# A change to a kernel

A Trainium2 kernel in raw Bass. Each change is traced through the code before it is run; then its result is given, and at the end why.

## The inputs

From the reference program:

~~~python
D_MODEL = 2048
BATCH = 1
SEQ = 256
DEPTH = 1
GRID_W = 64
CTX_LEN = 256
D_MIX = D_MODEL
D_ATTN = D_MIX // 2
D_RWKV = D_MIX - D_ATTN
HEAD_DIM = 64
N_HEADS_A = D_ATTN // HEAD_DIM
N_KV_HEADS = 4
GQA_GROUP = N_HEADS_A // N_KV_HEADS
WINDOW = 128
BLOCK = 128
BAND = BLOCK + 2 * WINDOW
ROPE_BASE = 10000.0
RWKV_HEAD = 64
N_HEADS_R = D_RWKV // RWKV_HEAD
D_DECAY_LORA = max(32, int(round(1.8 * D_RWKV ** 0.5 / 32)) * 32)
D_AAA_LORA = max(32, int(round(1.8 * D_RWKV ** 0.5 / 32)) * 32)
D_GATE_LORA = max(32, int(round(0.6 * D_RWKV ** 0.8 / 32)) * 32)
D_FF = -(-(8 * D_MODEL) // (3 * 256)) * 256
NORM_EPS = 1e-6
LNX_EPS = 64e-5
MASK_VALUE = -1e30
ATTN_SPLITS = (D_ATTN, N_KV_HEADS * HEAD_DIM, N_KV_HEADS * HEAD_DIM)
RWKV_SPLITS = (D_RWKV, D_RWKV, D_RWKV, D_DECAY_LORA, D_DECAY_LORA, D_AAA_LORA, D_AAA_LORA, D_GATE_LORA)
D_IN_ATTN = sum(ATTN_SPLITS)
D_IN_RWKV = sum(RWKV_SPLITS)
D_IN = D_IN_ATTN + D_IN_RWKV
F32 = jnp.float32
DEPTH_2 = 2
def setup_inputs(seed=0):
    out = dict(first_inputs(seed))
    for name, value in second_inputs(seed + 1).items():
        if name != "x":
            out[name + "_2"] = value
    return out
def setup_inputs(seed=0):
    import zlib
    import numpy as np
    out = dict(_drawn_inputs(seed))
    spreads = {}
    factors = {'attn_sink': 8.0,
     'k_a': 4.019,
     'lnx_g': 7.203,
     'lnx_b': 8.0,
     'norm_b_2': 8.0,
     'mem_norm_g_2': 8.0,
     'kv_norm_g_2': 8.0,
     'final_norm_g_2': 2.727}
    for name, (base, spread) in spreads.items():
        noise = np.random.default_rng([zlib.crc32(name.encode()), seed]).standard_normal(out[name].shape)
        drawn = base * np.exp(spread * noise) if base else spread * noise
        out[name] = jnp.asarray(drawn.astype(out[name].dtype))
    for name, factor in factors.items():
        out[name] = (out[name] * factor).astype(out[name].dtype)
    return out
~~~

## The kernel

This version passes the check below. Parts that the changes do not touch are left out, as marked.

~~~python
import itertools
from collections import Counter
from contextlib import ExitStack
import numpy as np
import concourse.bass as bass
from concourse import mybir
F32 = mybir.dt.float32
F32R = mybir.dt.float32r
ALU = mybir.AluOpType
ACT = mybir.ActivationFunctionType
AX = mybir.AxisListType
MUL, ADD, SUB, MAX = ALU.mult, ALU.add, ALU.subtract, ALU.max
T = 256
NRAW = 6
NW = 4
AHEAD = 3
NEG = -1e30
# ... lines 18 to 25 stand in the diff
    + ["silu_s", "silu_v", "part_s", "ada_end", "mod_v"]
    + ["sq_s", "sum_mm", "mean_v", "root_s", "rms_v"]
# ... lines 28 to 34 left out
    + ["mh_mm", "mh_s", "mh_v", "rh_mm", "rh_s", "rh_v", "rh_g", "dh_mm", "dh_s", "dh_v"]
)
# ... lines 37 to 51 stand in the diff
        names += [*itertools.islice(modulation, before), ("w_k", 0, kg)]
    for name, nts, beside in BESIDE:
        for w in [(name, nt, kg) for nt in nts for kg in range(4)]:
# ... lines 55 to 61 left out
    def in_turns(name_a, a, name_b, b):
        names.extend(t for kg in range(4) for t in ((name_a, a, kg), (name_b, b, kg)))
    for k0, k1 in ((0, 4), (4, 8), (8, 11)):
# ... lines 65 to 72 stand in the diff
    for h in range(1, 4):
        add("w_in_a", [24 + h, 28 + h])
    for p in range(4):
        add("w_in_a", [p, 4 + p, 8 + 2 * p, 16 + 2 * p, 9 + 2 * p, 17 + 2 * p])
    def begun(name):
# ... lines 78 to 84 left out
    for p in range(8):
        add("w_in_b", [p, 8 + p, 16 + p])
        add("w_kv", [p, 16 + p, 32 + p, 8 + p, 24 + p, 40 + p])
        add("w_in_b", [24 + p])
# ... lines 89 to 95 stand in the diff
TILES = weight_stream()
GATE = next(t.j for t in TILES if t.name == "w_out")
RWKV_DONE = 4
def run_all(*gens):
    live = list(gens)
    while live:
        for g in list(live):
            for _ in range(g[1]):
                if next(g[0], "end") == "end":
                    live.remove(g)
                    break
# ... lines 107 to 114 left out
def rest(g):
    for _ in g:
        pass
# ... lines 118 to 123 left out
def limited(g, n):
    for _ in range(n):
        if next(g, "end") == "end":
            return
        yield
def chain(*gens):
    for g in gens:
        yield from g
# ... lines 132 to 148 left out
class Program:
    own_sem = None
    end_sem = None
    def __init__(self, mem, io, out, sems, table, e=None):
        self.A, self.io, self.out, self.sems, self.table = mem.__getitem__, io, out, sems, table
        self.e, self.live = (e, True) if e is not None else (Silent(), False)
        self.seen, self.count, self.i, self.split, self.gate, self.g = {}, Counter(), 0, 0, GATE, 0
# ... lines 156 to 158 left out
    def sig(self, name, key, by=1):
        self.count[name] += by
        if self.live:
            assert self.table[name, key] == self.count[name], (name, key)
        else:
            assert (name, key) not in self.table, (name, key)
            self.table[name, key] = self.count[name]
        return self.sems[name]
    def wait_ge(self, name, key):
        if not self.live:
            return
        v = self.table[name, key]
        if v > self.seen.get(name, 0):
            self.seen[name] = v
            self.e.wait_ge(self.sems[name], v)
    def own(self):
        return self.sig(self.own_sem, self.count[self.own_sem])
    def wait_own(self):
        if self.count[self.own_sem]:
            self.wait_ge(self.own_sem, self.count[self.own_sem] - 1)
# ... lines 179 to 187 left out
    def bank(self, b, name, key):
        pass
# ... lines 190 to 195 left out
    def cst(self, name, n):
        o = COLS[name]
        return self.cs[:, o:o + n]
    def names(self):
        A = self.A
# ... lines 201 to 204 left out
        self.xt, self.mix, self.mod, self.sc, self.sc16 = A("x"), A("mix"), A("mod"), A("sc"), A("sc16")
        self.gs, self.cols, self.phc = A("gs"), A("cols"), A("phc")
# ... lines 207 to 212 left out
        wk = A("work")
        self.work4 = [wk[:, 1024 * i:1024 * i + 1024].rearrange("p (c n) -> p c n", c=4) for i in range(7)]
# ... lines 215 to 220 stand in the diff
        self.gd = wk[:, 7168:7680].rearrange("p (c n) -> p c n", c=2)
        self.kT, self.qT, self.rT = A("xk"), A("hb_q"), A("hb_r")
        self.ts, self.ts_rem = self.cst("ts", 56), A("tsr")
# ... lines 224 to 228 left out
        self.parts = [wk[:, 7168 + 256 * i:7424 + 256 * i] for i in range(2)]
# ... lines 230 to 256 left out
        self.cos2, self.sin2 = self.phc[:, 0:256], self.phc[:, 256:512]
    def schedule(self):
# ... lines 259 to 267 stand in the diff
        both = [(fb, 0, "B", 128 * fb, "both", 0) for fb in range(2)]
        xonly = self.xonly
# ... lines 270 to 285 stand in the diff
        run_all((dense, 1), (limited(attention, 20), 1), (self.key_norms(), 1))
        self.rwkv_lora()
# ... lines 288 to 296 left out
        self.f2 = self.fence()
        self.reload_x()
# ... lines 299 to 310 stand in the diff
                rest(self.gemm("ffn2", n, range(k0, k1), self.halved("B", "HB"), "v2",
                               lambda j, n=n, part=part: self.ev_x(j, n, 5, 4 if part == 2 else None), kbase=k0))
# ... lines 313 to 328 left out
        self.norm_in_place(1, 7)
        self.end()
# ... lines 331 to 339 stand in the diff
    def squares(self, r):
        yield from range(6)
    def next_tile(self, name, nt, kg):
        i = self.i
        self.i += 1
        t = TILES[i]
        assert (t.name, t.nt, t.kg) == (name, nt, kg), (t.name, t.nt, t.kg, name, nt, kg)
        self.split_ahead(i)
        return t
# ... lines 349 to 353 left out
    def split_tile(self, t):
        pass
    def raw_of(self, t):
# ... lines 357 to 377 stand in the diff
        return 6 if R < 2 else 2 + R % 2 if R < 10 else 7
# ... lines 379 to 389 stand in the diff
        pool = 2 if self.ada_active else 4
        self.g = -(-self.g // nb) * nb
        job = Job((name, nt, kbase), [(self.g + b) % pool for b in range(nb)], outs[0][2][0] == "W")
        self.g += nb
        for b, at in enumerate(job.banks):
            self.bank(at, "ev_" + frees[0], (job.key, b if frees[1:] else 0))
        begun = set()
        kgs = list(kgs)
        for at, kg in enumerate(kgs):
# ... lines 399 to 416 left out
        for lay in range(2):
# ... lines 418 to 420 left out
    def dense(self):
        self.ada_active = True
        last = []
# ... lines 424 to 445 left out
    normed = attn = no_steps
# ... lines 447 to 514 left out
        for _ in range(2):
# ... lines 516 to 519 left out
        for _ in adv:
# ... lines 521 to 561 left out
        self.gate = len(TILES)
# ... lines 563 to 584 left out
        for i, _ in enumerate(g):
# ... lines 586 to 615 left out
    def pipeline(self, groups, ratio, normed, later=iter(())):
        heads = None
        for tiles, after in groups:
# ... lines 619 to 627 left out
    def pipeline_tight(self, groups):
        before = None
        for tiles, after in groups:
# ... lines 631 to 639 left out
            before = after([m for m, _ in made])
# ... lines 641 to 697 left out
        for _ in range(2):
# ... lines 699 to 718 left out
class Tensor(Program):
# ... lines 720 to 723 left out
    def bank(self, b, name, key):
        if b in self.leaves:
            self.wait_ge(*self.leaves[b])
        self.leaves[b] = (name, key)
# ... lines 728 to 734 left out
    def squares(self, r):
        yield
        self.bank(6, "mean_v", r)
        for q in range(4):
            self.wait_ge("sq_s", (r, q))
            for c in range(4):
                m = self.e.matmul(self.X(2)[:, 0:T], self.ones, self.work4[q][:, c, :], start=(q == 0 and c == 0), stop=(q == 3 and c == 3))
            m.then_inc(self.sig("sum_mm", (r, q)), 1)
            yield
        yield
    def normed(self, k, r, dst):
        shift = k in SHIFTED
        for c in range(16):
            self.ready[dst, c] = ("n_lo_v" if shift or c % 2 == 0 else "n_lo_g", (k, c))
            yield
# ... lines 750 to 758 stand in the diff
            k = 4 * t.kg + g
            m = self.e.matmul(self.G(b)[32 * g:32 * g + 32, 0:256], self.sc16[:, 32 * k:32 * k + 32], raw[:, g, :],
                              start=(t.kg == 0), stop=(t.kg == 3), skip_group_check=True)
        m.then_inc(self.sig("ada_mm", t.a), 1)
    def ada_sum(self, nt):
        self.wait_ge("part_s", nt)
        part = self.part(nt)
        for fb in range(2):
            m = self.e.matmul(self.G(self.ada_bank(nt))[:, 256 + 2 * fb:258 + 2 * fb], part[:, 128 * fb:128 * fb + 128], self.cst("sel", 2),
                              start=True, stop=True, skip_group_check=True)
        m.then_inc(self.sig("ada_end", nt), 1)
    def products(self, t, job, outs, w, kg, begun, final):
        hi, lo = (v.rearrange("p (c n) -> p c n", c=4) for v in self.hi_lo(t))
        self.wait_ge("hi", t.n)
        self.wait_ge("lo_g" if t.n % 2 else "lo_v", t.n)
        for kc in range(4):
            for n, (bi, off, kind, c0, acts, tb) in enumerate(outs):
# ... lines 776 to 778 left out
                if acts == "both":
                    self.wait_ge(*self.ready["HA", k])
                    self.wait_ge(*self.ready["HB", k])
# ... lines 782 to 869 left out
    def key_norms(self):
        squares = self.A("sq2")
# ... lines 872 to 882 left out
        squares = self.A("sq")
# ... lines 884 to 1179 left out
        at = lambda m: self.ring[m % len(self.ring)]
# ... lines 1181 to 1213 left out
class Scalar(Program):
    own_sem, end_sem = "own_s", "end_s"
    def act(self, out, in_, func, **kw):
        return self.e.activation(out, in_, func, **kw)
# ... lines 1218 to 1226 left out
    def squares(self, r):
        src = (self.m32, self.mix[:, 0:16, :], self.xt)[r]
        for q in range(4):
            if r:
                self.wait_ge(("ld_ctx", "ld_x")[r - 1], 3)
                self.wait_ge("sum_mm", (r - 1, q))
            else:
                self.wait_ge(f"ld_mem{q}", 0)
            self.act(self.work4[q], src[:, 4 * q:4 * q + 4, :], ACT.Square).then_inc(self.sig("sq_s", (r, q)), 1)
            yield
        yield
        self.root(r)
        yield
# ... lines 1240 to 1242 left out
    def normed(self, k, r, dst):
        hi = self.acts[dst][0]
        if k == 6:
            self.wait_fence(self.f6)
        for c in range(16):
            self.wait_ge("n_tmp", (k, c))
            if c == 0 and dst in self.used:
                self.wait_ge("mm", self.used[dst])
            tmp = self.norm_tm(k, c)[0]
            if k in SHIFTED:
                a = self.act(hi[:, c, :], tmp, ACT.Identity, bias=self.shift(k)[:, c:c + 1])
            else:
                a = self.act(hi[:, c, :], tmp, ACT.Copy)
# ... lines 1256 to 1265 stand in the diff
        self.wait_ge(f"raw{t.j % NRAW}", t.j)
        if t.n >= NW:
            self.wait_ge("mm", t.n - NW)
        if t.j >= GATE:
            self.wait_fence(self.f1)
        self.act(hi, self.raw_of(t), ACT.Copy).then_inc(self.sig("hi", t.n), 1)
    def ev_mem(self, job, m):
        self.wait_ge("mm", job.n)
# ... lines 1274 to 1279 left out
    def ev_shift2(self, job, dst, c, f):
        self.wait_ge("mm", job.n)
        self.wait_ge("gain_v", "ts")
        for fb in range(2):
            self.act(dst[:, c + fb, :], self.G(job.banks[fb]), ACT.Copy,
                     scale=self.ts_rem[:, f + fb:f + fb + 1]).then_inc(self.sig("own_part", (job.key, fb)), 1)
    def rope_raw(self, R, bank, off, w, scale, key):
        if R >= 4:
            self.wait_ge("rope_v", (R - 4, "add"))
        self.act(self.tm[R % 4], self.G(bank)[:, off:off + w], ACT.Copy, scale=scale).then_inc(self.sig("ev_s", key), 1)
    def ev_kA(self, job):
        self.wait_ge("mm", job.n)
# ... lines 1292 to 1295 left out
    def ev_vA(self, job):
        self.wait_ge("mm", job.n)
# ... lines 1298 to 1300 left out
    def ev_q(self, job, n):
        self.wait_ge("mm", job.n)
# ... lines 1303 to 1305 left out
    def ev_r(self, job, n):
        self.wait_ge("mm", job.n)
        self.wait_fence(self.hb_free)
        for fb in range(2):
            f = 2 * n + fb
            self.act(self.rT[:, f, :], self.G(job.banks[0])[:, 256 * fb:256 * fb + 256], ACT.Copy,
# ... lines 1312 to 1318 stand in the diff
        for fb in range(2):
            self.wait_ge("ev_v", (job.key, fb - 1))
            self.act(self.gd[:, fb, :], self.gd[:, fb, :], ACT.Tanh, scale=0.5).then_inc(self.sig("own_part", (job.key, "t", fb)), 1)
    def attn(self):
# ... lines 1323 to 1329 left out
        def soft(j):
            c, p, k = j // 2, self.pbuf[j % 2], 8 * (j % 8)
            self.wait_ge("at_v", (j, "nm"))
            for half in range(2):
                self.act(p[:, half, :], p[:, half, :], ACT.Exp, bias=self.cols[:, k + 2 + half:k + 3 + half],
                         accum_out=self.cols[:, k + 4 + half:k + 5 + half]).then_inc(self.sig("at_s", (j, half, "e")), 1)
# ... lines 1336 to 1344 left out
        def result(j):
            c, qb = divmod(j, 2)
            if qb:
                self.wait_ge("at_mm", (j, "o"))
                self.act(self.mix[:, c, :], self.X(3)[:, 0:256], ACT.Copy).then_inc(self.sig("at_s", (c, "out")), 1)
# ... lines 1350 to 1362 left out
                context(j + 2)
            yield
# ... lines 1365 to 1370 stand in the diff
        self.wait_ge("rope_v", (9, "add"))
        for i, (dst, name) in enumerate((("rwc", "rwkv_c"), ("wup", "w_up"), ("w0r", "w0"))):
# ... lines 1373 to 1378 stand in the diff
        self.act(to_b[:, 0], b[:, 0, :, ::-1], ACT.Tanh).then_inc(self.sig("kk_s", "lora1"), 1)
        self.act(to_f[:, 1], f[:, 1], ACT.Copy).then_inc(self.sig("kk_s", "lora2"), 1)
# ... lines 1381 to 1383 left out
    def key_norms(self):
        self.wait_fence(self.hb_free)
        for c in range(8):
            if c >= 2:
                self.wait_ge("kk_mm", c - 2)
            self.act(self.A("sq2")[:, c % 2, :], self.kT[:, c, :], ACT.Square, scale=self.cst("k_k", 8)[:, c:c + 1]).then_inc(self.sig("kk_s", ("sq", c)), 1)
# ... lines 1390 to 1392 left out
        flat = inverse.rearrange("p b c h -> p (b c h)")
        self.wait_ge("kk_v", "max")
        self.act(flat, flat, ACT.Sqrt).then_inc(self.sig("kk_s", "rt"), 1)
        yield
    def key_scales(self):
        inverse = self.A("inv")
        self.wait_ge("mm", self.used["HA"])
        for c in range(8):
            self.wait_ge("kk_v", "rc")
            self.act(self.A("sq")[:, c, :].rearrange("p (b h n) -> p b h n", b=4, h=2),
                     inverse[:, :, c, :].unsqueeze(3).to_broadcast([128, 4, 2, 64]), ACT.Copy).then_inc(self.sig("kk_s", ("wide", c)), 1)
# ... lines 1404 to 1412 left out
    def bonus_a(self, c, k):
# ... lines 1414 to 1416 left out
        for d in range(2):
            at = 32 + 8 * d + c
            self.act(self.th[:, c % 2, d, :], self.ps[:, k + d, 0:256], ACT.Tanh, bias=self.cols[:, at:at + 1],
                     scale=0.5).then_inc(self.sig("out_s", (c, "th" if d else "th0")), 1)
# ... lines 1421 to 1423 left out
        self.act(rk, rk, ACT.Identity, scale=self.cols[:, 16 + c:17 + c], bias=self.cols[:, 24 + c:25 + c]).then_inc(self.sig("out_s", (c, "rk1")), 1)
# ... lines 1425 to 1435 left out
        self.act(lw, lw, ACT.Tanh, scale=0.5).then_inc(self.sig("pre_s", (n, "lw0")), 1)
        self.wait_ge("pre_s", (n, "lw0"))
        self.act(lw, lw, ACT.Identity, scale=-0.5 * DECAY, bias=self.A("hk")[:, 16:17]).then_inc(self.sig("pre_s", (n, "lw")), 1)
# ... lines 1439 to 1444 left out
        self.act(t, t, ACT.Tanh, scale=0.5).then_inc(self.sig("pre_s", (n, "t")), 1)
# ... lines 1446 to 1496 left out
    def split_mix(self, key, dst, c, n, src):
# ... lines 1498 to 1501 left out
        else:
            for last in self.used_before.values():
                self.wait_ge("mm", last)
            b = key[0] == "w_out_b"
            if key[1] >= 4:
                self.wait_ge("mh_v", (7 if b else 3, "mix"))
            elif b:
                self.wait_ge("dh_v", (4 * key[1] + 3, "mix"))
            else:
                self.wait_ge("rh_g", 2 * key[1] + 1)
        self.act(self.acts[dst][0][:, c:c + n, :], self.mix[:, src:src + n, :], ACT.Copy).then_inc(self.sig("sp_hi", key), 1)
# ... lines 1513 to 1518 stand in the diff
        if n >= 3:
# ... lines 1520 to 1524 left out
    def glu_gate(self, job, j):
# ... lines 1526 to 1528 left out
        self.wait_ge("mm", job.n)
        self.act(s[:, 2:4, :], self.low(job), ACT.Copy).then_inc(self.sig("glu_s", (j, "a")), 1)
        self.wait_ge("ev_v", (job.key, 0))
        self.act(s[:, 0:2, :], s[:, 2:4, :], ACT.Tanh, scale=0.5).then_inc(self.sig("glu_s", (j, "th")), 1)
    def swiglu(self, job, j, pos):
        s = self.work4[j % 4]
        self.wait_ge("mm", job.n)
# ... lines 1536 to 1538 left out
        if "HB" in self.used:
            self.wait_ge("mm", self.used["HB"])
        self.act(self.acts["HB"][0][:, pos:pos + 2, :], s[:, 2:4, :], ACT.Copy).then_inc(self.sig("glu_hi", j), 1)
# ... lines 1542 to 1549 left out
        at = 8 * lay + n
# ... lines 1551 to 1553 left out
    def finish_on(self, kind, job, m):
        dst = self.ring[m % len(self.ring)]
# ... lines 1556 to 1562 left out
        else:
            for c in range(2):
                R = self.ropes + c
# ... lines 1566 to 1569 left out
    def mem_head(self, h, mk, mv, mq, mg, ch):
# ... lines 1571 to 1580 left out
        for qb in range(2):
            pq = p[:, 256 * qb:256 * qb + 256]
            self.act(pq, pq, ACT.Exp, bias=self.cols[:, k + 2 + qb:k + 3 + qb], scale=1.0 / 16,
                     accum_out=self.cols[:, k + 4 + qb:k + 5 + qb]).then_inc(self.sig("mh_s", (h, qb, "e")), 1)
# ... lines 1585 to 1609 left out
    def dil_head(self, ms, c, h, last):
        for qb in range(2):
# ... lines 1612 to 1616 left out
            self.act(p, p, ACT.Exp, bias=self.cols[:, k + 1:k + 2], scale=128 ** -0.5,
                     accum_out=self.cols[:, k + 2:k + 3]).then_inc(self.sig("dh_s", (u, "e")), 1)
# ... lines 1619 to 1628 left out
class Vector(Program):
    own_sem, end_sem = "own_v", "end_v"
    def tt(self, out, a, b, op):
        return self.e.tensor_tensor(out, a, b, op)
    def stt(self, *a):
        return self.e.scalar_tensor_tensor(*a)
# ... lines 1635 to 1649 left out
    def squares(self, r):
        yield from range(5)
        self.inverse_root(r, self.X(2), (r, 3))
        yield
# ... lines 1654 to 1661 left out
    def normed(self, k, r, dst):
        gain = {0: self.cst("mem_g", 16), 1: self.gs[:, 16:32], 2: self.gs[:, 0:16], 3: self.gs[:, 0:16], 4: self.cst("norm_a", 16),
                5: self.cst("norm_b", 16), 6: self.cst("kv_g", 16)}[k]
        src = {0: self.m32, 1: self.mix}.get(k, self.xt)
        if k == 3:
            self.wait_ge("mod_v", 39)
            self.stt(self.gs[:, 0:16], self.mods[:, 4, 0, :], 1.0, self.cst("norm2", 16), ADD, MUL).then_inc(self.sig("gain_v", "g2"), 1)
            self.wait_ge("gain_v", "g2")
        if k == 1 or k == 2:
            self.wait_ge("gain_v", "g1")
        self.wait_ge("rms_v", r)
        for c in range(16):
            tmp, later = self.norm_tm(k, c)
            if c >= later:
                self.wait_ge("n_hi", (k, c - later))
                self.wait_lo(k, c - later)
            elif k == 6:
                self.wait_ge("n_lo_v", (5, 14))
                self.wait_ge("n_lo_g", (5, 15))
            if k > 2:
                self.wait_x(c)
            self.stt(tmp, src[:, c, :], gain[:, c:c + 1], self.rst[r % 2], MUL, MUL).then_inc(self.sig("n_tmp", (k, c)), 1)
            if c:
                self.norm_lo(k, dst, c - 1)
            yield
        self.norm_lo(k, dst, 15)
        yield
    def norm_lo(self, k, dst, c):
        tmp, hi, lo = self.norm_tm(k, c)[0], self.acts[dst][0][:, c, :].bitcast(F32), self.acts[dst][1][:, c, :]
        if k in SHIFTED:
            self.wait_ge("n_hi", (k, c))
            self.stt(lo, tmp, self.shift(k)[:, c:c + 1], hi, ADD, SUB).then_inc(self.sig("n_lo_v", (k, c)), 1)
        elif c % 2 == 0:
            self.wait_ge("n_hi", (k, c))
            self.tt(lo, tmp, hi, SUB).then_inc(self.sig("n_lo_v", (k, c)), 1)
    def wait_lo(self, k, c):
        self.wait_ge("n_lo_v" if k in SHIFTED or c % 2 == 0 else "n_lo_g", (k, c))
# ... lines 1699 to 1706 stand in the diff
        b = self.cst("ada_b", 96)[:, 2 * nt:2 * nt + 2].unsqueeze(2).to_broadcast([128, 2, 2])
        self.wait_ge("ada_end", nt)
        self.tt(dst, src, b, ADD).then_inc(self.sig("mod_v", nt), 1)
    def split_tile(self, t):
        if t.n % 2 == 0:
            hi, lo = self.hi_lo(t)
            self.wait_ge(f"raw{t.j % NRAW}", t.j)
            self.wait_ge("hi", t.n)
            self.tt(lo, self.raw_of(t), hi.bitcast(F32), SUB).then_inc(self.sig("lo_v", t.n), 1)
    def modulation(self):
        self.wait_ge("mod_v", 15)
        for t, at in ((0, 0), (1, 16)):
            self.stt(self.gs[:, at:at + 16], self.mods[:, 1, t, :], 1.0, self.cst("norm1", 16), ADD, MUL).then_inc(
# ... lines 1720 to 1737 left out
    def rope_rest(self, R, dst, sin):
        raw = self.tm[R % 4]
# ... lines 1740 to 1764 left out
    def attn(self):
        negative = self.gs[:, 16:32]
        def scores(j):
            c, qb = divmod(j, 2)
            p, k = self.pbuf[j % 2], 8 * (j % 8)
            mx, nm, es = self.cols[:, k:k + 2], self.cols[:, k + 2:k + 4], self.cols[:, k + 6:k + 8]
# ... lines 1771 to 1805 left out
    def rwkv_begin(self):
        cols = self.cols
# ... lines 1808 to 2000 left out
        for fb, part, key in parts:
# ... lines 2002 to 2035 left out
        dst = self.ring[m % len(self.ring)]
# ... lines 2037 to 2060 left out
        mx, nm, rs = (self.cols[:, k + i:k + i + 1] for i in range(3))
        self.e.tensor_reduce(mx, p, AX.X, MAX).then_inc(self.sig(name, (*of, "mx")), 1)
# ... lines 2063 to 2073 left out
        mx, nm, rs = (self.cols[:, k + 2 * i:k + 2 * i + 2] for i in range(3))
# ... lines 2075 to 2133 left out
class Gpsimd(Program):
    own_sem, end_sem = "own_g", "end_g"
    def tt(self, out, a, b, op):
        return self.e.tensor_tensor(out, a, b, op)
    def normed(self, k, r, dst):
        if k not in SHIFTED:
            hi, lo = self.acts[dst]
            for c in range(16):
                if c % 2:
                    self.wait_ge("n_hi", (k, c))
                    self.tt(lo[:, c, :], self.norm_tm(k, c)[0], hi[:, c, :].bitcast(F32), SUB).then_inc(self.sig("n_lo_g", (k, c)), 1)
                yield
            yield
    def split_tile(self, t):
        if t.n % 2:
            hi, lo = self.hi_lo(t)
# ... lines 2150 to 2168 left out
    def split_mix(self, key, dst, c, n, src):
        if not (key[0] in ("w_out_a", "w_out_b") and key[1] % 2 == 0):
            hi, lo = (v[:, c:c + n, :] for v in self.acts[dst])
# ... lines 2172 to 2176 left out
    def swiglu(self, job, j, pos):
        hi, lo = (v[:, pos:pos + 2, :] for v in self.acts["HB"])
        self.wait_ge("glu_hi", j)
        self.tt(lo, self.work4[j % 4][:, 2:4, :], hi.bitcast(F32), SUB).then_inc(self.sig("glu_lo", j), 1)
    def rotate(self, R, job, m):
        self.wait_ge("ld_ret", 0)
        if (self.ring_name, m - len(self.ring)) in self.freed:
            self.wait_ge(*self.freed[self.ring_name, m - len(self.ring)])
        dst = self.ring[m % len(self.ring)]
# ... lines 2186 to 2196 left out
class Sync(Program):
    def schedule(self):
        A, io = self.A, self.io
        self.e.dma_start(self.cs[:, 0:NCONST], io["consts"]).then_inc(self.sig("ld_const", 0, 16), 16)
        for q in range(4):
            self.e.dma_start(self.m32[:, 4 * q:4 * q + 4, :], io["memT"][:, 4 * q:4 * q + 4, :]).then_inc(self.sig(f"ld_mem{q}", 0, 16), 16)
        quarters = {start + 4 * q: (dst, src, name, q) for start, dst, src, name in
                    ((20, self.mix[:, 0:16, :], "ctxT", "ld_ctx"), (52, self.xt, "xT", "ld_x")) for q in range(4)}
        for t in TILES:
# ... lines 2206 to 2211 stand in the diff
                for end in ("end_mm", "end_s", "end_v", "end_g"):
                    self.wait_ge(end, RWKV_DONE)
# ... lines 2214 to 2220 stand in the diff
            src = io[t.name][t.nt, t.kg] if t.kind != "tail" else io[t.name][t.kg]
            self.e.dma_start(self.raw_of(t), src.rearrange("p c n -> p (c n)")).then_inc(self.sig(f"raw{t.j % NRAW}", t.j, 16), 16)
# ... lines 2223 to 2237 left out
def memory(nc, base):
    m = {}
    def at(name, off, shape, dt=F32):
        m[name] = nc.alloc_sbuf_tensor_at(name, [128, *shape], dt, offset=base + off)[:]
    K = 1024
# ... lines 2243 to 2245 left out
    x, hbh, hbl, hah, hal, mx = 56 * K, 72 * K, 88 * K, 104 * K, 120 * K, 136 * K
# ... lines 2247 to 2258 left out
    at("tsr", c + 5152, [28])
    at("cols", c + 5280, [64])
# ... lines 2261 to 2266 stand in the diff
    c += 6144
    at("work", c, [7680])
    at("vT", c, [8, 512])
    wk = c
    at("kk", hah, [8, 512])
    at("hal32", hal, [4096])
    at("hbl32", hbl, [4096])
    at("hb_r", hbh, [8, T])
    at("hb_q", hbh + 8192, [8, T])
    for i, n in enumerate(("X1", "BT1", "Xt1", "btok1", "ktok1", "AKA1", "ar1", "vtok1", "T1", "R", "U", "Z", "Pinv", "lw")):
        at(n, 4 * i * K, [1024])
# ... lines 2278 to 2289 left out
    at("sq", hal, [8, 512])
    at("sq2", mx + 8 * K, [2, 512])
# ... lines 2292 to 2298 stand in the diff
    at("ob", hbl + 8192, [2, 512])
    assert wk + 7680 * 4 + base <= 229344, wk + 7680 * 4 + base
    return m
def bass_program(nc, io, out):
    with ExitStack() as ctx:
        sems = {n: ctx.enter_context(nc.semaphore(n)) for n in SEMAPHORES}
        base = -(-nc.sbuf_base // 32) * 32
        mem = memory(nc, base)
        mem["ps"] = ctx.enter_context(nc.psum_tensor("ps", [128, 8, 512], F32))[:]
        table = {}
        for kind in (Sync, Tensor, Vector, Scalar, Gpsimd):
            kind(mem, io, out, sems, table).schedule()
        block = ctx.enter_context(nc.Block())
        block.sync(lambda e: Sync(mem, io, out, sems, table, e).schedule())
        block.tensor(lambda e: Tensor(mem, io, out, sems, table, e).schedule())
        block.vector(lambda e: Vector(mem, io, out, sems, table, e).schedule())
        block.scalar(lambda e: Scalar(mem, io, out, sems, table, e).schedule())
        block.gpsimd(lambda e: Gpsimd(mem, io, out, sems, table, e).schedule())
def tables():
# ... lines 2318 to 2348 left out
    parts = []
# ... lines 2350 to 2356 left out
    parts = [(i // (2 * n) == j // (2 * n)) & (i // n % 2 == 1) & (j // n % 2 == 0) for n in (1, 2, 4, 8, 16, 32)]
# ... lines 2358 to 2362 left out
def tiled(w, width=256):
    k, n = w.shape
    return np.ascontiguousarray(w.reshape(k // 512, 4, 128, n // width, width).transpose(3, 0, 2, 1, 4))
def kernel(**inputs):
# ... lines 2367 to 2371 left out
    w_in, w_out = g["w_in"][0], g["w_out"][0]
    wq = w_in[:, 0:1024].reshape(2048, 16, 64)[:, heads].reshape(2048, 1024)
# ... lines 2374 to 2379 left out
    val = dict(sel=tab["sel"], ident=tab["ident"], ones=tab["ones"], blk=tab["blk"], rot32=tab["rot32"], rot128=tab["rot128"], c=cc,
               ada_b=columns(g["ada_b"][0]), norm1=columns(g["norm1_g"][0]), norm2=columns(g["norm2_g"][0]),
               final1=columns(g["final_norm_g"]), norm_a=columns(g["norm_a_2"][0]), norm_b=columns(g["norm_b_2"][0]),
               mem_g=columns(g["mem_norm_g_2"]), kv_g=columns(g["kv_norm_g_2"]), final2=columns(g["final_norm_g_2"]),
               ts=np.concatenate(tsc, 1), a0=np.concatenate([columns(g["a0"][0, d]) for d in range(2)], 1),
# ... lines 2385 to 2394 stand in the diff
        w_in_b=tiled(g["w_in_b_2"][0]), w_out_b=tiled(g["w_out_b_2"][0]), mem0=tiled(g["w_mem_kv_2"][0]),
        mem1=tiled(g["w_mem_kv_2"][1]), w_kv=tiled(g["w_kv_2"]), w_up=g["w_up"][0].reshape(128, 1024),
        a_up=g["a_up"][0].reshape(128, 1024), w0=np.repeat(g["w0"][0], 64, axis=0), g_up=g["g_up"][0], attn_c=tab["attn_c"], ret_c=tab["ret_c"],
        decay=tab["decay"], dil_c=tab["dil_c"], rwkv_c=tab["rwkv_c"])
    nc = _bacc.Bacc("TRN2", target_bir_lowering=False, num_devices=1)
    io, feed = {}, {}
    for name, a in arrays.items():
        a = np.ascontiguousarray(a)
        feed[f"in_{name}"] = a
        io[name] = nc.dram_tensor(f"in_{name}", a.shape, mybir.dt.from_np(a.dtype), kind="ExternalInput").ap()
    io["mem_keep"] = nc.dram_tensor("mem_keep", (2, 8, 128, 512), F32, kind="Internal").ap()
    io["x_keep"] = nc.dram_tensor("x_keep", (128, 16, T), F32, kind="Internal").ap()
# ... lines 2407 to 2411 left out
~~~

## The check

Each version is built for the chip and then run in the instruction-level simulator with its race detector on. The run must end, and the outputs must be finite and agree with the reference within bounds. A version can fail by a data race, a semaphore race, a deadlock, NaN or inf, wrong values, a read of memory that it has not written, or a refusal by the build. The simulator fills memory that was never written with NaN and refuses most reads of bytes that still belong to an earlier tile. The race detector takes semaphore waits and drains, with what follows from them, as order. Queue order serves between TensorE's matmuls and transposes, except in the row-tile case below; on another engine it does not order a compute instruction's write after an earlier compute instruction's read, whatever the distance. It also counts as data races, when nothing orders them, two engines on one PSUM bank and 32-partition quadrant, reads included; two matmuls from different row tiles of one tiling mode into one bank and quadrant; and two Pool instructions in which different Q7 cores both read or both write the same 16 partitions, the cores being counted from each operand's start partition. A wait on an engine's compute instruction covers its earlier compute instructions. Most reads of SBUF or PSUM bytes last written under another tensor's name are refused, padding included.

## Change 1, to the kernel above

~~~diff
--- before.py
+++ after.py
@@ -18,8 +18,8 @@
 DECAY = float(np.exp(-0.5))
 SEMAPHORES = (
     [f"raw{i}" for i in range(NRAW)]
-    + ["hi", "lo_v", "lo_g", "mm", "ada_mm"]
-    + [f"ld_mem{i}" for i in range(4)] + ["ld_const", "ld_ctx", "ld_x", "ld_attn", "ld_rwkv", "ld_gup", "ld_x2", "ld_ret", "ld_x3", "ld_dil"]
+    + ["hi", "lo_v", "lo_g", "mm", "ada_mm", "ada_v"]
+    + [f"ld_mem{i}" for i in range(4)] + ["ld_const", "ld_c", "ld_ctx", "ld_x", "ld_attn", "ld_rwkv", "ld_gup", "ld_x2", "ld_ret", "ld_x3", "ld_dil"]
     + ["ld_dec0", "ld_dec1", "st_x", "st_out"]
     + [f"spill{i}" for i in range(6)] + [f"recall{i}" for i in range(4)]
     + ["own_s", "own_v", "own_g", "end_mm", "end_s", "end_v", "end_g"]
@@ -37,15 +37,19 @@
 class Tile:
     def __init__(self, j, name, nt, kg, w, kind, n, a):
         self.j, self.name, self.nt, self.kg, self.w, self.kind, self.n, self.a = j, name, nt, kg, w, kind, n, a
+BY_PE = range(0, 16, 2)
+MODULATION = [0, 2, 4, 1, 6, 3, 8, 5, 10, 7, 12, 9, 14, 11, 13, 15, *range(16, 48)]
+BESIDE_MEM = (1, 1, 1, 2)
+BESIDE_NORM = (1, 1, 1, 1)
+BESIDE = (("w_k", range(1, 4), 2), ("w_v", range(4), 2), ("w_wa", range(1), 1), ("w_ka", range(1), 1), ("w_va", range(1), 1), ("w_q", range(1), 2))
+BESIDE_FFN = (0, 5, 5, 5, 5, 5, 5, 2)
 EARLY = (4, 5, 0, 1, 2)
-BESIDE_NORM = (3, 3, 3, 3)
-BESIDE = (("w_k", range(1, 4), 3), ("w_v", range(4), 2), ("w_wa", range(1), 2), ("w_ka", range(1), 2), ("w_va", range(1), 2), ("w_q", range(1), 2))
 def weight_stream():
     names = []
-    modulation = iter([("ada", nt, kg) for nt in range(48) for kg in range(4)])
-    names.extend(itertools.islice(modulation, 16))
-    for w in [(f"mem{lay}", n, kg) for lay in range(2) for n in range(8) for kg in range(4)]:
-        names += [w, next(modulation)]
+    modulation = iter([("ada", BY_PE.index(nt), kg) if nt in BY_PE else ("adaT", nt, kg) for nt in MODULATION for kg in range(4)])
+    names.extend(itertools.islice(modulation, 4))
+    for i, w in enumerate((f"mem{lay}", n, kg) for lay in range(2) for n in range(8) for kg in range(4)):
+        names += [w, *itertools.islice(modulation, BESIDE_MEM[i % 4] if i < 48 else 1)]
     def add(name, nts, kgs=range(4)):
         names.extend((name, nt, kg) for nt in nts for kg in kgs)
     for kg, before in enumerate(BESIDE_NORM):
@@ -65,8 +69,9 @@
         if k0 == 0:
             in_turns("ffn1", 0, "ffn3", 0)
         for j in range(max(1, 2 * k0), 2 * k1):
-            add("ffn1", [j])
-            add("ffn3", [j])
+            beside = itertools.islice(modulation, BESIDE_FFN[j] if k0 == 0 else 0)
+            for w in [(name, j, kg) for name in ("ffn1", "ffn3") for kg in range(4)]:
+                names += [w, *itertools.islice(beside, 1)]
         for n in range(8):
             add("ffn2", [n], range(k0, k1))
     in_turns("w_in_a", 24, "w_in_a", 28)
@@ -89,7 +94,7 @@
     begun("w_out_b")
     out, n, a = [], 0, 0
     for j, (name, nt, kg) in enumerate(names):
-        kind = {"ada": "raw", "w_gd": "tail"}.get(name, "split")
+        kind = {"ada": "raw", "adaT": "raw", "w_gd": "tail"}.get(name, "split")
         out.append(Tile(j, name, nt, kg, 160 if name == "w_gd" else 256, kind, n, a))
         n, a = n + (kind != "raw"), a + (kind == "raw")
     return out
@@ -215,6 +220,9 @@
         self.spill = [wk[:, 4096 + 512 * i:4608 + 512 * i] for i in range(6)]
         self.mods = self.mod.rearrange("p (s c t) -> p s t c", s=6, t=2)
         self.vT = A("vT")
+        flat = self.vT.rearrange("p c n -> p (c n)")
+        self.silu_in = [self.mix[:, 16:24, :].rearrange("p c n -> p (c n)"), flat[:, 0:2048]]
+        self.silu_half = flat[:, 2048:4096]
         self.kA = wk[:, 4096:5120].rearrange("p (c n) -> p c n", c=2)
         self.vA = wk[:, 5120:6144].rearrange("p (b n) -> p b n", b=4)
         self.wdad = wk[:, 6144:7168].rearrange("p (c n) -> p c n", c=2)
@@ -259,9 +267,11 @@
         self.begin()
         modulation, memory = self.ada_all(), self.memory_kv()
         rest(self.squares(0))
-        run_all((self.normed(0, 0, "HB"), 2), (limited(modulation, 16), 1))
+        run_all((self.normed(0, 0, "HB"), 5), (limited(modulation, 4), 1))
         for r in (None, 1, 2):
-            run_all((limited(memory, 16), 1), (limited(modulation, 16), 1), (self.squares(r) if r else iter(()), 1))
+            if not r:
+                self.silu(0)
+            run_all((self.after(limited(memory, 16), modulation, BESIDE_MEM), 1), (self.squares(r) if r else iter(()), 1))
         self.modulation()
         run_all((memory, 1), (limited(modulation, 16), 1), (self.normed(2, 2, "HA"), 1))
         self.token_shift_gains()
@@ -270,16 +280,17 @@
         key_value = [self.gemm("w_k", n, range(4), both, "v2", lambda j, n=n: self.ev_shift2(j, self.kT, 2 * n, 8 + 2 * n)) for n in range(4)]
         key_value += [self.gemm("w_v", n, range(4), both, "v2", lambda j, n=n: self.ev_shift2(j, self.vT, 2 * n, 16 + 2 * n)) for n in range(4)]
         begun = [limited(g, n) for before in BESIDE_NORM for g, n in ((modulation, before), (key_value[0], 1))]
-        run_all((self.normed(1, 1, "HB"), 1), (chain(*begun), 1))
+        run_all((self.normed(1, 1, "HB"), 2), (chain(*begun), 1))
         token_major = [(a, 256 * tb, "A", 0, ("HA", "HB")[a], tb) for a in range(2) for tb in range(2)]
         lora_and_kv = [self.gemm("w_wa", 0, range(4), both, "v2", self.ev_lora),
                        self.gemm("w_ka", 0, range(4), both, "s2", self.ev_kA),
                        self.gemm("w_va", 0, range(4), token_major, "s2", self.ev_vA)]
-        run_all((chain(*key_value[:4]), 1), (limited(modulation, 36), 3))
-        run_all((chain(*key_value[4:], *lora_and_kv), 1), (limited(modulation, 56), 2))
+        run_all((chain(*key_value[:4]), 1), (limited(modulation, 24), 2))
+        run_all((chain(*key_value[4:]), 1), (limited(modulation, 32), 2))
+        run_all((chain(*lora_and_kv), 1), (limited(modulation, 12), 1))
         self.hb_free = self.fence()
         dense = self.dense()
-        run_all((limited(dense, 4), 1), (modulation, 2))
+        run_all((limited(dense, 4), 1), (limited(modulation, 8), 2))
         rest(limited(dense, 1))
         attention = self.attn()
         run_all((limited(dense, 12), 1), (limited(attention, 12), 1))
@@ -299,12 +310,13 @@
         for g in outs:
             rest(g)
         self.root_of_sums(3)
+        self.silu(1)
         for part, (k0, k1) in enumerate(((0, 4), (4, 8), (8, 11))):
             for j in range(2 * k0, 2 * k1):
                 gate = self.gemm("ffn1", j, range(4), self.halved("B", "HA"), "v", lambda g, j=j: self.glu_gate(g, j))
                 value = self.gemm("ffn3", j, range(4), self.halved("B", "HA"), "v", lambda g, j=j, k0=k0: self.swiglu(g, j, 2 * (j - 2 * k0)))
                 if j:
-                    rest(chain(gate, value))
+                    run_all((chain(gate, value), 1), (limited(modulation, BESIDE_FFN[j] if part == 0 else 0), 1))
                 else:
                     self.beside(self.normed(3, 3, "HA"), gate, value)
             for n in range(8):
@@ -331,9 +343,34 @@
     xonly = [(0, 256 * fb, "B", 128 * fb, "HA", 0) for fb in range(2)]
     def shift(self, k):
         return {1: self.mods[:, 0, 1, :], 2: self.mods[:, 0, 0, :], 3: self.mods[:, 3, 0, :]}[k]
+    def after(self, g, other, counts):
+        counts = itertools.cycle(counts)
+        for _ in g:
+            rest(limited(other, next(counts)))
+            yield
     def ada_all(self):
-        for nt in range(48):
-            yield from self.ada(nt)
+        before = None
+        for i, nt in enumerate(MODULATION):
+            for kg in range(4):
+                if nt in BY_PE:
+                    t = self.next_tile("ada", BY_PE.index(nt), kg)
+                    self.ada_tile(t)
+                else:
+                    t = self.next_tile("adaT", nt, kg)
+                    self.ada_rows(t, i)
+                if before and kg == 0:
+                    self.ada_part(*before)
+                if before and kg == 2:
+                    self.ada_sum(before[0])
+                    before = None
+                if kg == 3:
+                    if nt in BY_PE:
+                        before = (nt, t.a)
+                    else:
+                        self.ada_columns(nt, i)
+                yield
+    def row_sums(self, i):
+        return self.cols[:, 8 * (i % 4):8 * (i % 4) + 8].rearrange("p (k f t) -> p k f t", k=2, f=2)
     def ev_lora(self, job):
         self.spills_done()
         self.ev_shift2(job, self.wdad, 0, 24)
@@ -357,21 +394,10 @@
         return self.A("raw")[:, t.j % NRAW, 0:4 * t.w]
     def hi_lo(self, t):
         return self.A("wh")[:, t.n % NW, 0:4 * t.w], self.A("wl")[:, t.n % NW, 0:4 * t.w]
-    def ada(self, nt):
-        for kg in range(4):
-            self.ada_tile(self.next_tile("ada", nt, kg))
-            if nt not in (0, 16) and kg == 0:
-                self.ada_part(nt - 1)
-            if nt not in (0, 16) and kg == 2:
-                self.ada_sum(nt - 1)
-            if nt in (15, 47) and kg == 3:
-                self.ada_part(nt)
-                self.ada_sum(nt)
-            yield
     def part(self, nt):
-        return self.parts[nt % 2]
+        return self.parts[nt // 2 % 2]
     def ada_bank(self, nt):
-        return (4, 5, 7)[nt % 3]
+        return (4, 5, 7)[nt // 2 % 3]
     def norm_tm(self, k, c):
         return (self.tm[2 * k - 2 + c % 2], 2) if k in (1, 2) else (self.tm[c % 4], 4)
     def rope_bank(self, R):
@@ -379,11 +405,17 @@
     def rope_out(self, R):
         at = T * (R % 2) if R >= 10 else 0
         return self.G(self.rope_bank(R))[:, at:at + T]
+    def silu(self, again):
+        pass
     def ada_tile(self, t):
         pass
-    def ada_part(self, nt):
+    def ada_part(self, nt, last):
         pass
     def ada_sum(self, nt):
+        pass
+    def ada_rows(self, t, i):
+        pass
+    def ada_columns(self, nt, i):
         pass
     def gemm(self, name, nt, kgs, outs, frees, ev, w=256, kbase=0):
         nb = 1 + max(o[0] for o in outs)
@@ -750,9 +782,10 @@
         yield
     def ada_tile(self, t):
         raw = self.raw_of(t).rearrange("p (c n) -> p c n", c=4)
-        b = self.ada_bank(t.nt)
+        nt = BY_PE[t.nt]
+        b = self.ada_bank(nt)
         if t.kg == 0:
-            self.bank(b, "mod_v", t.nt)
+            self.bank(b, "mod_v", nt)
         self.wait_ge("silu_v", "sc16")
         self.wait_ge(f"raw{t.j % NRAW}", t.j)
         for g in range(4):
@@ -1256,10 +1289,21 @@
             a.then_inc(self.sig("n_hi", (k, c)), 1)
             yield
         yield
-    def ada_part(self, nt):
-        if nt >= 2:
-            self.wait_ge("ada_end", nt - 2)
-        self.wait_ge("ada_mm", 4 * nt + 3)
+    def silu(self, again):
+        for t in range(1 if again else 2):
+            if again:
+                self.wait_ge("ld_c", 2)
+                x = self.silu_in[1]
+            else:
+                self.wait_ge("ld_c", t)
+                x = self.silu_in[t]
+            if t:
+                self.wait_ge("silu_v", ("rows", 0))
+            self.act(self.silu_half, x, ACT.Tanh, scale=0.5).then_inc(self.sig("silu_s", ("rows", t + 2 * again)), 1)
+    def ada_part(self, nt, last):
+        if nt >= 4:
+            self.wait_ge("ada_end", nt - 4)
+        self.wait_ge("ada_mm", last)
         self.act(self.part(nt), self.G(self.ada_bank(nt))[:, 0:256], ACT.Copy).then_inc(self.sig("part_s", nt), 1)
     def split_tile(self, t):
         hi, lo = self.hi_lo(t)
@@ -1312,7 +1356,7 @@
                      scale=self.ts_rem[:, f:f + 1]).then_inc(self.sig("own_part", (job.key, fb)), 1)
     def ev_gd(self, job):
         self.wait_ge("mm", job.n)
-        self.wait_ge("ada_end", 47)
+        self.wait_ge("ada_end", BY_PE[-1])
         for fb in range(2):
             self.act(self.gd[:, fb, :], self.G(job.banks[0])[:, 256 * fb:256 * fb + 256], ACT.Copy,
                      scale=self.ts_rem[:, 26 + fb:27 + fb]).then_inc(self.sig("own_part", (job.key, fb)), 1)
@@ -1365,6 +1409,7 @@
         result(15)
         yield
     def rwkv_load(self):
+        self.wait_ge("mod_v", 39)
         self.e.dma_start(self.A("aup"), self.io["a_up"]).then_inc(self.sig("ld_rwkv", 0, 16), 16)
         self.wait_ge("at_mm", (15, "o"))
         self.wait_ge("at_v", (15, "mask"))
@@ -1373,6 +1418,7 @@
             self.e.dma_start(self.A(dst), self.io[name]).then_inc(self.sig("ld_rwkv", i + 1, 16), 16)
     def rwkv_lora(self):
         self.wait_ge("ev_v", (("w_wa", 0, 0), 1))
+        self.wait_ge("mod_v", 39)
         f, b = (self.wdad[h].rearrange("p l (o n) -> p l o n", o=2) for h in HALF)
         to_f, to_b = (self.A("lora")[h].rearrange("p l (o n) -> p l o n", o=2) for h in HALF)
         self.act(to_f[:, 0], f[:, 0], ACT.Tanh).then_inc(self.sig("kk_s", "lora0"), 1)
@@ -1513,6 +1559,7 @@
     def reload_x(self):
         self.wait_fence(self.f2)
         self.e.dma_start(self.xt, self.io["xT"]).then_inc(self.sig("ld_x2", 0, 16), 16)
+        self.e.dma_start(self.silu_in[1], self.io["c_rows"][0]).then_inc(self.sig("ld_c", 2, 16), 16)
     def ev_x(self, job, n, gate, r):
         if r is None:
             return
@@ -1699,8 +1746,34 @@
     def wait_x(self, c):
         if c in self.xdone:
             self.wait_ge(*self.xdone[c])
-    def ada_tile(self, t):
-        pass
+    def silu(self, again):
+        for t in range(1 if again else 2):
+            x = self.silu_in[1 if again else t]
+            self.wait_ge("silu_s", ("rows", t + 2 * again))
+            self.stt(x, self.silu_half, 1.0, x, ADD, MUL).then_inc(self.sig("silu_v", ("rows", t + 2 * again)), 1)
+    def ada_rows(self, t, i):
+        f, k = divmod(t.kg, 2)
+        raw, late = self.raw_of(t), t.nt >= 40
+        self.wait_ge(f"raw{t.j % NRAW}", t.j)
+        if t.nt < 16:
+            self.wait_ge("silu_v", ("rows", 1))
+            self.e.scalar_tensor_tensor(self.silu_half[:, 0:1024], raw, 0.5, self.silu_in[1][:, 1024 * k:1024 * k + 1024], MUL, MUL,
+                                        accum_out=self.row_sums(i)[:, k, f, 1:2]).then_inc(self.own(), 1)
+            self.wait_own()
+        x = self.silu_in[1 if late else 0]
+        self.wait_ge("silu_v", ("rows", 2 if late else 0))
+        self.e.scalar_tensor_tensor(raw, raw, 0.5, x[:, 1024 * k:1024 * k + 1024], MUL, MUL,
+                                    accum_out=self.row_sums(i)[:, k, f, 0:1]).then_inc(self.sig("ada_v", t.a), 1)
+        self.last_row = t.a
+    def ada_columns(self, nt, i):
+        n = 2 if nt < 16 else 1
+        r = self.row_sums(i)[:, :, :, 0:n]
+        dst = self.mod[:, 4 * nt:4 * nt + 4].rearrange("p (f t) -> p f t", t=2)[:, :, 0:n]
+        b = self.cst("ada_b", 96)[:, 2 * nt:2 * nt + 2].unsqueeze(2).to_broadcast([128, 2, n])
+        self.wait_ge("ada_v", self.last_row)
+        self.tt(dst, r[:, 0], r[:, 1], ADD).then_inc(self.own(), 1)
+        self.wait_own()
+        self.tt(dst, dst, b, ADD).then_inc(self.sig("mod_v", nt), 1)
     def ada_sum(self, nt):
         dst = self.mod[:, 4 * nt:4 * nt + 4].rearrange("p (f t) -> p f t", t=2)
         src = self.G(self.ada_bank(nt))[:, 256:260].rearrange("p (f t) -> p f t", t=2)
@@ -2206,6 +2279,9 @@
             if t.j in quarters:
                 dst, src, name, q = quarters[t.j]
                 self.e.dma_start(dst[:, 4 * q:4 * q + 4, :], io[src][:, 4 * q:4 * q + 4, :]).then_inc(self.sig(name, q, 16), 16)
+            if t.j == 6:
+                for i in range(2):
+                    self.e.dma_start(self.silu_in[i], io["c_rows"][i]).then_inc(self.sig("ld_c", i, 16), 16)
             if t.j == 146:
                 self.e.dma_start(self.phc[:, 0:1024], io["attn_c"]).then_inc(self.sig("ld_attn", 0, 16), 16)
             if t.j == GATE:
@@ -2214,7 +2290,7 @@
             if t.j >= NRAW:
                 old = TILES[t.j - NRAW]
                 if old.kind == "raw":
-                    self.wait_ge("ada_mm", old.a)
+                    self.wait_ge("ada_mm" if old.name == "ada" else "ada_v", old.a)
                 else:
                     self.wait_ge("hi", old.n)
                     self.wait_ge("lo_g" if old.n % 2 else "lo_v", old.n)
@@ -2261,6 +2337,7 @@
     c += 5664
     at("phc", c, [1536])
     at("rwc", c, [704])
+    at("sc16", c + 4096, [512])
     c += 6144
     at("rst", c, [2, T])
     at("tm", c + 2048, [4, T])
@@ -2292,7 +2369,6 @@
     at("inv", c - 6144, [4, 8, 2])
     at("gate0", mx + 20 * K, [4, T])
     at("gate1", c - 6144, [4, T])
-    at("sc16", mx + 22 * K, [512])
     at("gup", wk + 16384, [1024])
     at("gup2", wk + 20480, [1024])
     at("mu", hbh + 8192, [2048])
@@ -2385,10 +2461,13 @@
                k_k=columns(g["k_k"][0]), k_a=columns(g["k_a"][0]), r_k=columns(g["r_k"][0]), lnx_g=columns(g["lnx_g"][0]),
                lnx_b=columns(g["lnx_b"][0]), sink=np.broadcast_to(g["attn_sink"][0][heads][None, :], (128, 16)))
     fmaj = lambda a: np.ascontiguousarray(a.T.reshape(16, 128, T).transpose(1, 0, 2))
+    ada_w = g["ada_w"][0]
+    ada_t = ada_w.T.reshape(48, 2, 128, 2, 4, 256).transpose(0, 1, 3, 2, 4, 5).reshape(48, 4, 128, 4, 256)
+    c_rows = np.stack([np.broadcast_to(v, (128, 2048)) for v in (g["c"][0], g["c_ctx"])])
     gd = w_in[:, 4864:5024].reshape(4, 4, 128, 160).transpose(0, 2, 1, 3)
     arrays = dict(
         consts=np.concatenate([val[n] for n in COLS], 1), xT=fmaj(g["x"][0]), ctxT=fmaj(g["ctx"][0]), memT=fmaj(g["mem_2"][0]),
-        ada=tiled(g["ada_w"][0]), w_q=tiled(wq), w_ka=tiled(w_in[:, 1024:1280]), w_va=tiled(w_in[:, 1280:1536]),
+        ada=tiled(np.concatenate([ada_w[:, 256 * nt:256 * nt + 256] for nt in BY_PE], 1)), adaT=ada_t, c_rows=c_rows, w_q=tiled(wq), w_ka=tiled(w_in[:, 1024:1280]), w_va=tiled(w_in[:, 1280:1536]),
         w_r=tiled(w_in[:, 1536:2560]), w_k=tiled(w_in[:, 2560:3584]), w_v=tiled(w_in[:, 3584:4608]),
         w_wa=tiled(w_in[:, 4608:4864]), w_gd=gd, w_out=tiled(wo), ffn1=tiled(g["ffn_w1"][0]), ffn3=tiled(g["ffn_w3"][0]),
         ffn2=tiled(g["ffn_w2"][0]), w_in_a=tiled(g["w_in_a_2"][0]), w_out_a=tiled(g["w_out_a_2"][0]),
~~~

### Trace

1. The hunks, in order.
- SEMAPHORES: adds `ada_v`, `ld_c`.
- Stream: even nt 0..14 stay on TensorE ("ada"), the other 40 become "adaT"; new interleave counts; nt 40..47 move beside the FFN.
- `names`: `silu_in[0]` is `mix[:, 16:24]`; `silu_in[1]` and `silu_half` are the two halves of `vT`.
- `schedule`: new ratios, `silu(0)` in the memory phase, `silu(1)` before the FFN.
- `ada_all`, `after`, `row_sums` (`cols[:, 0:32]`); `part` and `ada_bank` indexed by nt // 2.
- Tensor `ada_tile`: bank keyed by nt.
- Scalar: `silu`, `ada_part(nt, last)`, `ev_gd` wait, two `mod_v` 39 waits, a DMA on `ld_c` key 2.
- Vector: `silu`, `ada_rows`, `ada_columns`.
- Sync: two DMAs on `ld_c` at t.j == 6; slot release on `ada_v`.
- Memory: `sc16` moves to `phc` + 4096; host arrays `adaT`, `c_rows`.

2. Do stream and schedule draw the same tiles? Stream: 4, then 48 memory tiles at (1,1,1,2) = 60, then 16, giving 80; BESIDE_NORM 4; BESIDE 24 + 32 + 4 + 4 + 4 + 8 = 76; total 160 = 40 nt. FFN: 5·6 + 2 = 32; total 192 = 48·4. Schedule: 4 + 60 + 16 + 4 + 24 + 32 + 12 + 8 = 160, then 32. In the FFN both sides put one modulation tile after each of the first five weight tiles. `modulation()` waits `mod_v` 15 after 64 tiles, and nt 15 is the sixteenth entry of MODULATION. The totals agree; the gemm's yields are left out.

3. The new semaphore `ld_c`. Sync issues

`for i in range(2): self.e.dma_start(self.silu_in[i], io["c_rows"][i]).then_inc(self.sig("ld_c", i, 16), 16)`

with no wait between the two trips. The table is filled Sync first, so ("ld_c", 0) = 16 and ("ld_c", 1) = 32. Scalar's `sig("ld_c", 2, 16)` uses Scalar's own `count`, which has no earlier `ld_c` entry, so ("ld_c", 2) = 16.

4. Scalar `silu(0)`, trip t = 0: `self.wait_ge("ld_c", t)` waits for 16, then Tanh reads `silu_in[0]`. Can 16 be reached before DMA 0 has landed? The Trainium skill, "DMA: Bandwidth & Descriptors", states that each DMA engine adds one on its own completion, and that with two DMAs in flight on one semaphore the early completions of the second can fill the count awaited for the first. Both DMAs are [128, 2048] fp32, 1 MiB each, spread over 16 engines and in flight together. The printed waits for `ld_ctx` and `ld_x` go to the full count: `self.wait_ge(("ld_ctx", "ld_x")[r - 1], 3)` is 64 of 64, and `ld_mem{q}` has one semaphore per DMA. No line orders DMA 1's increments after this wait. Trip t = 1 waits for 32, the full count, which is sound. The doubt is the wait at 16.

5. Scalar `silu(1)`: `self.wait_ge("ld_c", 2)` looks up 16. `seen["ld_c"]` is already 32 from trip t = 1, so `v > self.seen.get(name, 0)` is false and no wait is emitted. The build does not object: on the live pass Scalar's count is again 16 and `assert self.table[name, key] == self.count[name]` holds. Tanh then reads `silu_in[1]` with nothing tying it to the DMA of `reload_x`, which takes the semaphore to 48. Lines 1515 to 1517 are left out. A wait on `ld_x2` would not cover this DMA, since it is issued after the `xT` load on another semaphore. This is a data race, far later in the run.

6. Order between the two Tanh trips on `silu_half`: the second write follows `self.wait_ge("silu_v", ("rows", 0))`, which covers Vector's read. Vector's `silu` waits `silu_s` ("rows", t) before overwriting `x` in place, which also covers Scalar's read of `x`. That pair is closed.

7. `ada_rows`, first trip nt 1, i = 3, slot `cols[:, 24:32]`. It waits on `raw`, then `silu_v` ("rows", 1). The scratch write to `silu_half[:, 0:1024]` follows Vector's own last read through that wait, and Scalar's write through `silu_s`. `wait_own` stands between the read of `raw` and the in-place write. The next trip's scratch write follows that `wait_own` too. Sync refills the slot after `ada_v` of `old.a`. Operands are all SBUF fp32 from partition 0, width 1024 = 4·256. Whether the builder accepts `accum_out` on `scalar_tensor_tensor`, the Trainium skill does not say.

8. Values. (tanh(x/2) + 1)·x = 2·silu(x), and the 0.5 in the product restores it. `ada_t` is (nt, f, p, k, 4, 256) transposed to (nt, f, k, p, ...), so kg = 2f + k, matching `divmod(t.kg, 2)`. `ada_columns` waits `ada_v` of `last_row`, adds k = 0 and 1, then the bias at column 2·nt + f. For nt ≥ 16 only t = 0 is written; `shift` reads t = 1 only in section 0, and `modulation()` in section 1, both nt < 16. The indices hold.

9. Slot reuse in `row_sums`: i = 3, 5, 7 give slots 3, 1, 3. The read by `ada_columns` at i = 3 is covered by its `wait_own` before i = 7 writes. In the FFN, i = 40..47 overwrites `cols[:, 0:32]`, which attention and RWKV used; their last readers lie before `f2`, and those lines are left out.

10. Lifetime of the `vT` halves. `silu_in[1]` and `silu_half` are last touched by Vector at nt 15. `ev_shift2` on `w_v` writes `vT` on Scalar after `gain_v` "ts", which Vector signals in `token_shift_gains`, later than nt 15 on its queue; a wait covers the earlier instructions. `work4[0..3]` is bytes 0..16383 of `wk`, the same bytes as `vT`. Scalar's `squares(0)` writes them under the name "work" before `silu(0)`, and TensorE reads them. Sync's DMA at t.j == 6 comes before the `t.j >= NRAW` waits in that trip, and no printed wait on `sum_mm` precedes it; lines 2156 to 2158 and the tail of the loop are partly left out. Worse, `squares(1)` writes `work4[q]` for q = 0..3 during r = 1, while nt 3, 5, 7 still read `silu_in[1]`. This depends on `at("work", c...)` and `at("vT", c...)` sharing `c`, which the printed lines show. However `squares` uses `work4[q]`, so the overlap is real.

11. Timing of step 10. DMA 1 writes `wk` bytes 0..8191, that is `work4[0]` and `work4[1]`. Sync's first six trips need no wait (t.j < NRAW), so the DMA is issued near the start, unordered with Scalar's `Square` into `work4[0]`, which waits only on `ld_mem0`. No semaphore links the two writers. This occurs in `rest(self.squares(0))`, ahead of `silu(0)` on Scalar's queue, so it precedes the wait of step 4.

12. `sc16` at `phc` + 4096 lies above `attn_c`'s `phc[:, 0:1024]` and inside the 6144 bytes; no growth. PSUM: nt 0, 2, 4 take banks 4, 5, 7, with `bank` waiting `mod_v` of nt − 6, and `ada_part` waiting `ada_end` nt − 4 for the same `parts` slot. Closed.

13. Ranking. The write of `c_rows[1]` into the bytes of `work4[0:2]` is unordered with Scalar's squares and TensorE's reads on every schedule, and it is met first. The omitted wait of step 5 comes last. The forecast is a data race at the start of the run.

Verdict before the run: it fails with a data race (chance of passing: 2 in 100).

### Result

The version failed with a data race.

~~~text
RaceCondition: Single-core race (core 0)
WRITE(work_67) without proper synchronization with prior op WRITE(vT_68) that updates ld_c to 32, but this WRITE only waited on ld_c >= 0. The prior op is SDMA packets on HWDGE queue of SP (qSPDynamicHW) engines 0,1,2,3,4,5,6,7,8,9,10,11,12,13,14,15 (#12 on engine 0).
Prior Instruction I-128 :  SP DMACopy out=[dt.float32@vT_68_set:[[4096, 128], [1, 2048]]] in=[dt.float32@in_c_rows_set+262144:[[2048, 128], [1, 2048]]] queue=qSPDynamicHW mode=Copy oob_is_err=True cce_op=AluOpType.bypass single_packet=False ant_dge_precooked=True  update:S[ld_c]+=16
Current Instruction I-38264 : ACT Activation wait:S[ld_mem0]>=16 out=[dt.float32@work_67_set:[[7680, 128], [1, 1024]]] in=[dt.float32@hal32_70_set:[[4096, 128], [1, 1024]], 0, 1, 0] func=ActivationFunctionType.Square  update:S[sq_s]++1
~~~

## Trying a fix

Steps 10 and 11 found it: `vT_68` is `silu_in[1]`, `work_67` is `work4[0]`, and I-38264 is `squares(0)`, holding only `ld_mem0`. The FFN's `work4[j % 4]` repeats the overlap. Repair needs other bytes there, plus a separate count for step 5.

~~~diff
--- before.py
+++ after.py
@@ -20,5 +20,5 @@
     [f"raw{i}" for i in range(NRAW)]
     + ["hi", "lo_v", "lo_g", "mm", "ada_mm", "ada_v"]
-    + [f"ld_mem{i}" for i in range(4)] + ["ld_const", "ld_c", "ld_ctx", "ld_x", "ld_attn", "ld_rwkv", "ld_gup", "ld_x2", "ld_ret", "ld_x3", "ld_dil"]
+    + [f"ld_mem{i}" for i in range(4)] + ["ld_const", "ld_c0", "ld_c1", "ld_c2", "st_c", "ld_ctx", "ld_x", "ld_attn", "ld_rwkv", "ld_gup", "ld_x2", "ld_ret", "ld_x3", "ld_dil"]
     + ["ld_dec0", "ld_dec1", "st_x", "st_out"]
     + [f"spill{i}" for i in range(6)] + [f"recall{i}" for i in range(4)]
@@ -221,5 +221,5 @@
         self.mods = self.mod.rearrange("p (s c t) -> p s t c", s=6, t=2)
         self.vT = A("vT")
-        flat = self.vT.rearrange("p c n -> p (c n)")
+        flat = A("kk").rearrange("p c n -> p (c n)")
         self.silu_in = [self.mix[:, 16:24, :].rearrange("p c n -> p (c n)"), flat[:, 0:2048]]
         self.silu_half = flat[:, 2048:4096]
@@ -1291,14 +1291,16 @@
         yield
     def silu(self, again):
-        for t in range(1 if again else 2):
-            if again:
-                self.wait_ge("ld_c", 2)
-                x = self.silu_in[1]
-            else:
-                self.wait_ge("ld_c", t)
-                x = self.silu_in[t]
+        if again:
+            for last in self.used.values():
+                self.wait_ge("mm", last)
+            self.wait_ge("st_c", 0)
+            self.e.dma_start(self.silu_in[0], self.io["silu_keep"]).then_inc(self.sig("ld_c2", 0, 16), 16)
+            return
+        for t in range(2):
+            self.wait_ge(f"ld_c{t}", 0)
             if t:
                 self.wait_ge("silu_v", ("rows", 0))
-            self.act(self.silu_half, x, ACT.Tanh, scale=0.5).then_inc(self.sig("silu_s", ("rows", t + 2 * again)), 1)
+                self.e.dma_start(self.io["silu_keep"], self.silu_in[0]).then_inc(self.sig("st_c", 0, 16), 16)
+            self.act(self.silu_half, self.silu_in[t], ACT.Tanh, scale=0.5).then_inc(self.sig("silu_s", ("rows", t)), 1)
     def ada_part(self, nt, last):
         if nt >= 4:
@@ -1560,5 +1562,4 @@
         self.wait_fence(self.f2)
         self.e.dma_start(self.xt, self.io["xT"]).then_inc(self.sig("ld_x2", 0, 16), 16)
-        self.e.dma_start(self.silu_in[1], self.io["c_rows"][0]).then_inc(self.sig("ld_c", 2, 16), 16)
     def ev_x(self, job, n, gate, r):
         if r is None:
@@ -1748,8 +1749,8 @@
             self.wait_ge(*self.xdone[c])
     def silu(self, again):
-        for t in range(1 if again else 2):
-            x = self.silu_in[1 if again else t]
-            self.wait_ge("silu_s", ("rows", t + 2 * again))
-            self.stt(x, self.silu_half, 1.0, x, ADD, MUL).then_inc(self.sig("silu_v", ("rows", t + 2 * again)), 1)
+        for t in range(0 if again else 2):
+            x = self.silu_in[t]
+            self.wait_ge("silu_s", ("rows", t))
+            self.stt(x, self.silu_half, 1.0, x, ADD, MUL).then_inc(self.sig("silu_v", ("rows", t)), 1)
     def ada_rows(self, t, i):
         f, k = divmod(t.kg, 2)
@@ -1761,6 +1762,10 @@
                                         accum_out=self.row_sums(i)[:, k, f, 1:2]).then_inc(self.own(), 1)
             self.wait_own()
-        x = self.silu_in[1 if late else 0]
-        self.wait_ge("silu_v", ("rows", 2 if late else 0))
+        x = self.silu_in[0]
+        self.wait_ge("silu_v", ("rows", 0))
+        if t.nt >= 16:
+            self.wait_ge("st_c", 0)
+        if late:
+            self.wait_ge("ld_c2", 0)
         self.e.scalar_tensor_tensor(raw, raw, 0.5, x[:, 1024 * k:1024 * k + 1024], MUL, MUL,
                                     accum_out=self.row_sums(i)[:, k, f, 0:1]).then_inc(self.sig("ada_v", t.a), 1)
@@ -2282,5 +2287,5 @@
             if t.j == 6:
                 for i in range(2):
-                    self.e.dma_start(self.silu_in[i], io["c_rows"][i]).then_inc(self.sig("ld_c", i, 16), 16)
+                    self.e.dma_start(self.silu_in[i], io["c_rows"][i]).then_inc(self.sig(f"ld_c{i}", 0, 16), 16)
             if t.j == 146:
                 self.e.dma_start(self.phc[:, 0:1024], io["attn_c"]).then_inc(self.sig("ld_attn", 0, 16), 16)
@@ -2484,4 +2489,5 @@
     io["mem_keep"] = nc.dram_tensor("mem_keep", (2, 8, 128, 512), F32, kind="Internal").ap()
     io["x_keep"] = nc.dram_tensor("x_keep", (128, 16, T), F32, kind="Internal").ap()
+    io["silu_keep"] = nc.dram_tensor("silu_keep", (128, 2048), F32, kind="Internal").ap()
     out = nc.dram_tensor("out_0", (128, 16, T), F32, kind="ExternalOutput").ap()
     bass_program(nc, io, out)
~~~

The early rows sit in `kk`, likely idle until `normed(2, 2, "HA")`, whose `n_tmp` wait covers Vector's last reads. The first row is kept in DRAM and reloaded into `mix[:, 16:24]` once the projection's matmuls have ended, so the FFN needs no scratch. Each DMA has its own semaphore. SBUF does not grow. The risk is a left-out user of `mix[:, 16:24]` or `hah`, or a missing order on `cols` or the last gates. A pass is somewhat more likely than not. Chance of passing: 58 in 100.

The patched version passed the check.

The run confirms that the row buffers off `work`, with their new waits, satisfy the check; no chip ran it. The patch cures the fault. It gives up `silu(1)`'s Tanh and Vector's product there for a DRAM store and reload, and that reload's `mm` waits may order more than needed. The try guessed at left-out lines for `hah` and `mix[:, 16:24]`. No run tested the `ld_c` split or the FFN part alone.

## Why change 1 failed

A DMA's write and an engine's write to the same bytes need an order between them, whatever names the bytes carry; the message reports a pair without one. `at("work", c, [7680])` and `at("vT", c, [8, 512])` put both names at one address. Before the change the first printed writer of `vT` was `ev_shift2` on `w_v`, behind its `mm` and `gain_v` waits.

A chip would be harmed too, by the code: `squares(1)` rewrites `work4` while nt 5 and 7 still need those rows (not run).

The trace in hindsight. Steps 10 and 11 decided it, and the message names their pair.

- Step 5, "Lines 1515 to 1517 are left out": `reload_x` is printed whole.
- Step 10, "lines 2156 to 2158": these are not Sync's, whose loop is printed up to the DMA.
- Step 10, "last touched by Vector at nt 15": in the failing version `silu(1)` and nt 40..47 touch those halves again, beside `work4[j % 4]` in the FFN.
- Step 10, "nt 3, 5, 7": at 20 tiles a round, r = 1 holds nt 8, 5, 10, 7, 12, and nt 3 falls a round earlier.

The failing run got past the build to the race detector, which settles step 7's doubt on whether the builder accepts `accum_out`. Step 5 was not tested alone: the patched version gives each load its own semaphore, together with the move. Steps 2 and 9 rested on left-out lines. Step 2's "each of the first five weight tiles" holds only for j = 1..6: by `BESIDE_FFN`, j = 0 takes none and j = 7 takes two.

To carry over. When a change borrows a named SBUF buffer as early scratch, look up every other name whose bytes overlap it. Check that each new write is ordered against every read and write under those names, and each new read against every write, for as long as the scratch is live.
